# A change to a kernel

A Trainium2 kernel in Tile for eight cores. Each change is traced through the code before it is run; then its result is given, and at the end why.

## The inputs

From the reference program:

~~~python
D_MODEL = 1024
BATCH = 1
SEQ = 1024
DEPTH = 1
CTX_LEN = 256
GRID_W = 64
D_CONV = 1024
CONV_W = 3
N_Q_HEADS = 8
N_KV_HEADS = 2
HEAD_DIM = 128
GROUP = N_Q_HEADS // N_KV_HEADS
ROPE_THETA = 10000.0
D_FF = 2816
Q_BLOCK = 128
EPS = 1e-6
N_MOD = 9
Q_W = N_Q_HEADS * HEAD_DIM
KV_W = N_KV_HEADS * HEAD_DIM
PIECE_WIDTHS = (D_CONV, D_CONV, D_CONV, Q_W, KV_W, KV_W, 2 * D_MODEL)
D_IN = int(sum(PIECE_WIDTHS))
SPLITS = tuple(int(s) for s in np.cumsum(PIECE_WIDTHS)[:-1])
kernel_name = "hybrid_shortconv_gqa_macaron_dit_layer"
_drawn_inputs = setup_float32
def setup_float32(seed: int = 0) -> dict:
    key = jax.random.key(0)
    ks = jax.random.split(key, 24)
    def nrm(k, shape, scale):
        return jax.random.normal(k, shape, jnp.float32) * scale
    def gain(k, shape):
        return 1.0 + 0.1 * jax.random.normal(k, shape, jnp.float32)
    L = DEPTH
    return {
        "x": nrm(ks[0], (BATCH, SEQ, D_MODEL), 1.0),
        "c": nrm(ks[1], (BATCH, D_MODEL), 1.0),
        "ctx": nrm(ks[2], (BATCH, CTX_LEN, D_MODEL), 1.0),
        "c_ctx": nrm(ks[3], (D_MODEL,), 1.0),
        "w_mod": nrm(ks[4], (L, D_MODEL, N_MOD * D_MODEL), 0.5 * D_MODEL ** -0.5),
        "b_mod": nrm(ks[5], (L, N_MOD * D_MODEL), 0.02),
        "norm1_g": gain(ks[6], (L, D_MODEL)),
        "norm2_g": gain(ks[7], (L, D_MODEL)),
        "norm3_g": gain(ks[8], (L, D_MODEL)),
        "ffn1_w_in": nrm(ks[9], (L, D_MODEL, 2 * D_FF), D_MODEL ** -0.5),
        "ffn1_w_out": nrm(ks[10], (L, D_FF, D_MODEL), D_FF ** -0.5),
        "w_in": nrm(ks[11], (L, D_MODEL, D_IN), D_MODEL ** -0.5),
        "conv_w": nrm(ks[12], (L, CONV_W, D_CONV), CONV_W ** -0.5),
        "q_norm_g": gain(ks[13], (L, HEAD_DIM)),
        "k_norm_g": gain(ks[14], (L, HEAD_DIM)),
        "w_branch_conv": nrm(ks[15], (L, D_CONV, D_MODEL), D_CONV ** -0.5),
        "w_branch_attn": nrm(ks[16], (L, Q_W, D_MODEL), Q_W ** -0.5),
        "w_out": nrm(ks[17], (L, D_MODEL, D_MODEL), D_MODEL ** -0.5),
        "ffn2_w_in": nrm(ks[18], (L, D_MODEL, 2 * D_FF), D_MODEL ** -0.5),
        "ffn2_w_out": nrm(ks[19], (L, D_FF, D_MODEL), D_FF ** -0.5),
        "final_g": gain(ks[20], (D_MODEL,)),
    }
def setup_float32(seed=0):
    import zlib
    import numpy as np
    out = dict(_drawn_inputs(seed))
    spreads = {}
    factors = {'ctx': 8.0,
     'c_ctx': 5.192,
     'b_mod': 2.722,
     'norm1_g': 3.453,
     'norm3_g': 4.015,
     'q_norm_g': 8.0,
     'k_norm_g': 8.0}
    for name, (base, spread) in spreads.items():
        noise = np.random.default_rng([zlib.crc32(name.encode()), seed]).standard_normal(out[name].shape)
        drawn = base * np.exp(spread * noise) if base else spread * noise
        out[name] = __import__('jax').numpy.asarray(drawn.astype(out[name].dtype))
    for name, factor in factors.items():
        out[name] = (out[name] * factor).astype(out[name].dtype)
    return out
def setup_inputs():
    return {k: jnp.asarray(v).astype(jnp.bfloat16) for k, v in setup_float32(0).items()}
~~~

## The kernel

This version passes the check below. Parts that the changes do not touch are left out, as marked.

~~~python
from contextlib import ExitStack
import ml_dtypes
import numpy as np
from concourse import mybir, bass
from concourse.libnrt import (
    TRN2_NUM_CORES_PER_NODE,
    PhysicalAddress,
    get_dma_mask_from_physical,
    logical_to_physical_core_id,
)
from concourse.kernels.custom_comms.operand import DstId, remote_transfer
NODE = TRN2_NUM_CORES_PER_NODE
GR = [list(range(8))]
BF = mybir.dt.bfloat16
# ... lines 15 to 19 left out
P = 128
KD = 8
D = 1024
HID = 1408
NJ = 11
# ... lines 25 to 30 stand in the diff
    return {
        "ctx": (None, T4, None),
        "ffn1_w_out": (None, "hbm", None),
        "ffn2_w_out": (None, "hbm", None),
        "conv_w": (None, None, "hbm"),
# ... lines 36 to 43 left out
    same = all(
        logical_to_physical_core_id(l, 0, trn_type="TRN2")
        == logical_to_physical_core_id(l, 1, trn_type="TRN2")
        for l in range(NODE)
    )
    return NODE if same else 4 * NODE
def send(tc, cc, sem, plan, each, barrier_aps, wait_of=None):
    for arm in tc.SwitchCoreId([mybir.EngineType.Pool], n=n_arms()):
# ... lines 52 to 54 left out
        for r, dst, src in plan(me):
            pd = phys_of_rank(arm, r)
            peers.append((get_dma_mask_from_physical(arm.pa.phys, pd), PhysicalAddress.from_phys(pd), dst, src))
        for reach, pa, dst, src in sorted(peers, key=lambda v: v[0].bit_count()):
# ... lines 59 to 63 left out
            transfers.append(
                remote_transfer(
# ... lines 66 to 68 left out
                    src=src,
                    dst=dst,
# ... lines 71 to 80 left out
def exchange(tc, dst, src):
    with tc.collective(replica_groups=GR, alternate_barrier_sems=True, shared_outs=[dst], sems=1) as cc:
        send(tc, cc, cc.sems[0], lambda me: [(me ^ 1, dst, src)], 16, [dst])
        cc.wait_inc(cc.sems[0], 16, acquire=[dst])
def gather16(tc, dst, src):
    with tc.collective(replica_groups=GR, alternate_barrier_sems=True, shared_outs=[dst], sems=1) as cc:
        inc = cc.remote_dma_broadcast_einops(dst, src, remote_sem=cc.sems[0], repeat="R p f -> S (R p) f")
        cc.wait_inc(cc.sems[0], inc, acquire=[dst])
def after(tc, inst, *on):
    for o in on:
        tc.add_manual_dep(
            inst.ins,
            o.ins.name,
            mybir.DependencyInfo(mybir.DependencyClass.Sync, mybir.DependencyReason.DATA),
            reason="weights behind an exchange",
        )
def rope_tables():
# ... lines 98 to 112 left out
    ident = np.eye(128, dtype=np.float32)
# ... lines 114 to 117 left out
def kernel(tc, ins, outs):
# ... lines 119 to 123 left out
    ident_d = nc.inline_tensor(np.stack([ident_np, swap_np], 1).astype(ml_dtypes.bfloat16), name="ident_swap")
# ... lines 125 to 128 left out
    V, S_, G, Tn = nc.vector, nc.scalar, nc.gpsimd, nc.tensor
    E = mybir.EngineType
    with ExitStack() as top:
        pool = top.enter_context(tc.tile_pool(name="main", bufs=1))
        es = top.enter_context(ExitStack())
        pes = top.enter_context(ExitStack())
        early = es.enter_context(tc.tile_pool(name="early", bufs=1))
        pp = pes.enter_context(tc.tile_pool(name="psum", bufs=8, space=bass.MemoryType.PSUM))
        top.enter_context(tc.manual_schedule(engines={E.PE, E.Activation, E.DVE, E.SP}))
        def ps(dt=F32):
            return pp.tile([P, 512] if dt == F32 else [P, 1024], dt, name="ps", tag="ps")
        def preload(name):
            S_.preload_act_table_set(name)
        LNEXP, EXPT, SILU = "natural_log_exp_and_others", "exp_and_others", "silu_and_others"
# ... lines 143 to 151 stand in the diff
        G.dma_start(out=vec2[8:16], in_=ins["norm3_g"][:].rearrange("o (k p) -> (o k) p", p=P))
        G.dma_start(out=vec2[16:28], in_=ins["conv_w"][0].rearrange("j (k p) -> (j k) p", p=P))
        G.dma_start(out=vec2[28:29], in_=ins["q_norm_g"][:, :])
        G.dma_start(out=vec2[29:30], in_=ins["k_norm_g"][:, :])
        ident, swap = idb[:, 0], idb[:, 1]
        ones = pool.tile([P, P], BF, name="ones")
# ... lines 158 to 174 stand in the diff
                d = nc.sync.dma_start(
# ... lines 176 to 183 stand in the diff
                wt = pool.tile([P, nj, D], BF, name=f"{n}_{i}", tag=f"ffn_out_{i}")
                d = nc.sync.dma_start(out=wt[:], in_=ins[name][0][j0 * P : (j0 + nj) * P, :].rearrange("(k p) c -> p k c", p=P))
# ... lines 186 to 192 stand in the diff
        V.tensor_copy(out=vT[:, 0:96], in_=pv[:, 0:96])
        sc = pool.tile([P, KD, 2], BF, name="sc")
        S_.activation(sc[:].rearrange("p k e -> p e k"), vT[:, 0:16].rearrange("p (e k) -> p e k", e=2), ACT.Silu)
        bT = vT[:, 16:88]
        gT = [vT[:, 88:96], vT[:, 96:104], vT[:, 104:112]]
        cw = vT[:, 112:124]
        modT = pool.tile([P, 72, 2], F32, name="modT")
        row = early.tile([2, 256], F32, name="row1")
        rows = early.tile([16, 256], F32, name="rows1")
        row2 = early.tile([2, 896], F32, name="row2")
        rows2 = early.tile([16, 896], F32, name="rows2")
        identf = pool.tile([P, P], F32, name="identf")
# ... lines 205 to 218 stand in the diff
                Tn.transpose(pt[:, j * 16 : (j + 1) * 16], rows_[:, j * P : (j + 1) * P], identf[0:16, 0:16])
            V.tensor_add(
                out=modT[:, first : first + 8 * nblk].rearrange("p (r j) e -> p j r e", j=nblk),
# ... lines 222 to 240 stand in the diff
        tab = pool.tile([P, 2, 256], F32, name="tab")
        nc.sync.dma_start(out=tab[:], in_=tab_d[bass.ds(t, 1)].rearrange("o p c n -> p (o c) n"))
        hmask = pool.tile([P, 2], F32, name="hmask")
        nc.sync.dma_start(out=hmask[:], in_=mask_d[bass.ds(t, 1)].rearrange("o p c -> p (o c)"))
        rstd = pool.tile([P, NT], F32, name="rstd")
        def rstd_act(sums, dst, scale):
            S_.activation(dst, sums, ACT.Ln, bias=epst[:], scale=scale)
            S_.activation(dst, dst, ACT.Exp, scale=-0.5)
# ... lines 249 to 277 stand in the diff
            jj = 0
            for ci, (j0, nj) in enumerate(HCH):
                for j in range(nj):
                    if 2 * n <= 512:
                        pa = ps()
                        A, B = pa[:, 0:n], pa[:, n : 2 * n]
                    else:
# ... lines 285 to 292 stand in the diff
                    jj += 1
# ... lines 294 to 304 stand in the diff
                        Tn.matmul(pm[0:2, 0:448], sc[:, k], wm2[:, k, c0 : c0 + 448], start=k == 0, stop=k == KD - 1)
                    V.tensor_copy(out=row2[:, c0 : c0 + 448], in_=pm[0:2, 0:448])
                gather16(tc, rows2[:], row2[:])
        ffn_in(f1, 0, NT, mod2)
        snd = [pool.tile([P, KD, b - a], BF, name=f"snd{c}") for c, (a, b) in enumerate(CH)]
        rcv = [pool.tile([P, KD, b - a], BF, name=f"rcv{c}") for c, (a, b) in enumerate(CH)]
        PARTS = (((0, 64, 1), (64, 192, 0)), ((192, 322, 0),))
        def f1o_mm(c, d):
            a, b = CH[c]
            pm = ps()
# ... lines 315 to 335 stand in the diff
        a2, b2 = mod_ab(3, 4, 1)
        a3, b3 = mod_ab(6, 7, 2)
        gqk = pool.tile([P, 2], F32, name="gqk")
        V.tensor_scalar(gqk[:, 0:1], vT[:, 124:125], 128.0 ** -0.5, None, ALU.mult)
        V.tensor_copy(out=gqk[:, 1:2], in_=vT[:, 125:126])
# ... lines 341 to 343 left out
        mid = es.enter_context(tc.tile_pool(name="mid", bufs=1, reuse_waits="tile"))
        wb = mid.tile([P, 2, KD, 512], BF, name="wb", tag="wb")
        wo = mid.tile([P, 4, D], BF, name="wo", tag="wo")
        win = ExitStack()
        wpool = win.enter_context(tc.tile_pool(name="win", bufs=1, reuse_waits="tile"))
        wi = {}
        def load_wi(nme, segs, where=wpool, tag=None, shape=None, gate=()):
            tot = sum(g[1] for g in segs)
            wt = where.tile([P, KD, tot], BF, name=f"wi_{nme}", tag=tag or f"wi_{nme}")
            o = 0
            for base, ln in segs:
                d = nc.sync.dma_start(
                    out=wt[:, :, o : o + ln], in_=ins["w_in"][0][:, bass.ds(w * ln + base, ln)].rearrange("(k p) c -> p k c", p=P)
                )
# ... lines 358 to 366 stand in the diff
                ks = slice(4 * h, 4 * h + 4)
                r = V.tensor_add(out=xT[:, ks, a:b], in0=xT[:, ks, a:b], in1=rcv[c][:, ks])
                S_.activation(sq[c][:, ks], xT[:, ks, a:b], ACT.Square)
            return r
        def norm2(c):
            a, b = CH[c]
            pm = ps()
            col_sums(pm, 0, c, b - a)
            rstd_act(pm[:, 0 : b - a], rstd[:, a:b], 1.0 / D)
# ... lines 376 to 392 stand in the diff
            tot = ctx_n + nh * n
            qg = pool.tile([P, 512], BF, name="qg", tag="qg", bufs=2)
            S_.activation(qg[:, 0:tot], pq[:, 0:tot], ACT.Copy, scale=gqk[:, gcol : gcol + 1])
            qs = pool.tile([P, 512], BF, name="qs", tag="qs", bufs=2)
            S_.activation(qs[:, 0:tot], pq[:, 0:tot], ACT.Square)
            def rest():
                pr = ps()
# ... lines 400 to 416 left out
        def kv_part(c):
            a = CH[c][0]
            cn, lt = (64, LT[c]) if c == 0 else (0, LT[c])
            pk = ps()
            for k in range(KD):
                Tn.matmul(pk[:, 0 : cn + P], wi["kv"][:, k, 0:P], h[:, k, a : a + cn + P], start=k == 0, stop=k == KD - 1)
            rest = rope_norm(pk, 1, P, c * P, 1, msg[:, c * P : c * P + P].unsqueeze(1), ctx_n=cn)
            pvv = ps()
            for k in range(KD):
                Tn.matmul(pvv[:, 0:P], h[:, k, lt : lt + P], wi["kv"][:, k, P : 2 * P], start=k == 0, stop=k == KD - 1)
            if c == 0:
                for k in range(KD):
                    Tn.matmul(pvv[:, P : P + 64], wi["kv"][:, k, P : 2 * P], h[:, k, 0:64], start=k == 0, stop=k == KD - 1)
                V.tensor_copy(out=msg[:, 576:640], in_=pvv[:, P : P + 64])
            V.tensor_copy(out=msg[:, 320 + c * P : 448 + c * P], in_=pvv[:, 0:P])
            return rest
        def conv_in(c, ct):
            lt = LT[c]
            m = P if c == 0 else 130
            pc = ps()
            for i, nme in enumerate(("bg", "cg", "vc")):
                for k in range(KD):
                    Tn.matmul(pc[:, i * 130 : i * 130 + m], wi[nme][:, k, ct * P : ct * P + P], h[:, k, lt : lt + m], start=k == 0, stop=k == KD - 1)
            S_.copy(out=bg[:, ct, c * P : c * P + P], in_=pc[:, 0:P])
            cgs = pool.tile([P, 130], BF, name="cgs", tag="cgs", bufs=2)
            S_.copy(out=cgs[:, 0:m], in_=pc[:, 130 : 130 + m])
            V.tensor_mul(out=uw[:, ct, 1 + c * P : 1 + c * P + P], in0=cgs[:, 0:P], in1=pc[:, 260 : 260 + P])
            if c == 1:
                hl = pool.tile([P, 2], F32, name="hl", tag="hl", bufs=2)
# ... lines 446 to 482 stand in the diff
        yown = late.tile([P, 4, 256], BF, name="yown")
        yoth = late.tile([P, 4, 256], BF, name="yoth")
        for cp in range(2):
            py = ps()
            for i in range(2):
                ct = 2 * cp + i
                for j in range(3):
# ... lines 490 to 499 stand in the diff
        for i, nme in enumerate(("w_branch_conv", "w_branch_attn")):
            d = nc.sync.dma_start(out=wb[:, i, 0:4], in_=ins[nme][0][bass.ds(w * 512, 512), :].rearrange("(k p) c -> p k c", p=P))
            if i == 0:
# ... lines 503 to 518 stand in the diff
        mm = [late.tile([P, 4, P], BF, name=f"mm{c}") for c in range(2)]
        v4 = lambda ap: ap.rearrange("p (k n) -> p k n", k=4)
        def scores(u):
            c, hh = divmod(u, 4)
            q = qT[:, hh, c * P : c * P + P]
            s = pS.tile([P, 1536], F32, name="s", tag="s")
            Tn.matmul(s[:, 0:512], q, kvr[:, 0:2, 0:256], start=True, stop=True)
            Tn.matmul(s[:, 512:1024], q, kvr[:, 2:4, 0:256], start=True, stop=True)
            Tn.matmul(s[:, 1024:1280], q, kvr[:, 0:4, 256:320], start=True, stop=True)
            mx = late.tile([P, 1], F32, name="mx", tag="mx", bufs=3)
# ... lines 529 to 535 stand in the diff
        def normalize(pb, sm):
            V.reciprocal(sm[:], sm[:])
            V.tensor_scalar(pb[:], pb[:], sm[:], None, ALU.mult)
        def p_transpose(pb):
            pT = late.tile([P, 10, P], BF, name="pT", tag="pT", bufs=2)
            for g in range(2):
                pt = psf(BF)
                for i in range(5):
                    Tn.transpose(pt[:, i * P : i * P + P], pb[:, (g * 5 + i) * P : (g * 5 + i + 1) * P], ident)
                dst = pT[:, g * 5 : g * 5 + 5].rearrange("p a b -> p (a b)")
                if g == 0:
                    V.tensor_copy(out=dst, in_=pt[:, 0:640])
                else:
                    S_.copy(out=dst, in_=pt[:, 0:640])
            return pT
        def p_v(u, pT):
            c, hh = divmod(u, 4)
            po = psf()
# ... lines 554 to 560 stand in the diff
            pg = psf()
            for ct in range(4):
                for k in range(KD):
                    Tn.matmul(pg[:, ct * P : ct * P + P], wi[nme][:, k, ct * P : ct * P + P], h[:, k, lt : lt + P], start=k == 0, stop=k == KD - 1)
            S_.activation(gt[:, i * 4 : i * 4 + 4, c * P : c * P + P], v4(pg[:]), ACT.Tanh, scale=0.5)
        def branch(c, i, alloc):
            cs = slice(c * P, c * P + P)
            py = alloc()
            for ct in range(4):
                for j in range(KD):
                    if i == 0:
                        src = yown[:, j, cs] if j < 4 else yoth[:, j - 4, cs]
                    else:
                        src = oown[c][:, j] if j < 4 else ooth[c][:, j - 4]
                    Tn.matmul(py[:, ct * P : ct * P + P], wb[:, i, j, ct * P : ct * P + P], src, start=j == 0, stop=j == KD - 1)
# ... lines 576 to 582 stand in the diff
        x2r = [s[:].rearrange("p k n -> p (k n)")[:, 0 : KD * P].rearrange("p (k n) -> p k n", k=KD) for s in rcv]
        def w_out_part(c, hf, alloc):
            pm = alloc()
            for d in range(4):
                dd = hf * 4 + d
                for i in range(4):
                    Tn.matmul(pm[:, d * P : d * P + P], wo[:, i, dd * P : dd * P + P], mm[c][:, i], start=i == 0, stop=i == 3)
            ks = slice(hf * 4, hf * 4 + 4)
            V.tensor_mul(out=x2s[c][:, ks], in0=v4(pm[:]), in1=gate2[:, ks].to_broadcast([P, 4, P]))
# ... lines 592 to 623 stand in the diff
            col_sums(pm, 0, c, P)
# ... lines 625 to 645 stand in the diff
        res = [late.tile([P, D], BF, name=f"res{c}") for c in range(2)]
        junk = pool.tile([P, D], BF, name="junk", tag="tmp2")
        def x2_rows(c):
            lt = LT[c]
            for hf in range(2):
# ... lines 651 to 657 stand in the diff
            lt = LT[c]
            for hf in range(2):
                hs = slice(hf * 512, hf * 512 + 512)
                pm = ps()
                for i in range(NJ):
                    Tn.matmul(pm[:], h1[:, i, lt : lt + P], f2o(i)[:, hs], start=i == 0, stop=i == NJ - 1)
# ... lines 664 to 679 stand in the diff
                        return []
# ... lines 681 to 705 stand in the diff
~~~

## The check

Each version is built for the chip and then run in the instruction-level simulator with its race detector on. The run must end, and the outputs must be finite and agree with the reference within bounds. A version can fail by a data race, a semaphore race, a deadlock, NaN or inf, wrong values, a read of memory that it has not written, or a refusal by the build. The simulator fills memory that was never written with NaN and refuses most reads of bytes that still belong to an earlier tile. Tile gives a tile its slot at its first write; tiles of one tag take their slots in the order in which the code first writes them, while other ready work may be reordered; a deadlock over slots is found when the kernel is built.

## Change 1, to the kernel above

~~~diff
--- before.py
+++ after.py
@@ -25,6 +25,7 @@
 EPS = 1e-6
 NT = 322
 CH = ((0, 192), (192, 322))
+KO = (0, 2, 1, 3, 4, 6, 5, 7)
 LT = (64, 192)
 HCH = ((0, 2), (2, 3), (5, 3), (8, 3))
 def input_shard_spec():
@@ -143,9 +144,9 @@
         vec = early.tile([96, P], BF, name="vec")
         vec2 = early.tile([30, P], BF, name="vec2")
         idb = pool.tile([P, 2, P], BF, name="idb")
+        S_.dma_start(out=idb[:], in_=ident_d[:])
         S_.dma_start(out=vec[0:8], in_=ins["c"][:].rearrange("o (k p) -> (o k) p", p=P))
         S_.dma_start(out=vec[8:16], in_=ins["c_ctx"][:].rearrange("(k p) -> k p", p=P))
-        S_.dma_start(out=idb[:], in_=ident_d[:])
         S_.dma_start(out=vec[16:88], in_=ins["b_mod"][:].rearrange("o (k p) -> (o k) p", p=P))
         S_.dma_start(out=vec[88:96], in_=ins["norm1_g"][:].rearrange("o (k p) -> (o k) p", p=P))
         G.dma_start(out=vec2[0:8], in_=ins["norm2_g"][:].rearrange("o (k p) -> (o k) p", p=P))
@@ -158,17 +159,26 @@
         V.memset(ones[:], 1.0)
         epst = pool.tile([P, 1], F32, name="epst")
         V.memset(epst[:], EPS)
+        st = pool.tile([P, 4], F32, name="st")
+        V.memset(st[:], 1.0)
+        warm = pool.tile([P, 256], BF, name="warm")
+        V.memset(warm[:], 0.0)
+        def warm_up(n):
+            for _ in range(n):
+                Tn.matmul(wps[:, 0:256], warm[:, 0:P], warm[:], start=True, stop=True)
+        wps = ps()
+        warm_up(24)
         wm1 = early.tile([P, KD, 256], BF, name="wm1")
         nc.sync.dma_start(out=wm1[:], in_=ins["w_mod"][0][:, bass.ds(pid * 256, 256)].rearrange("(k p) c -> p k c", p=P))
         xl = [pool.tile([P, D], BF, name=f"xl{i}", tag=f"tmp{i}") for i in range(2)]
         xc = pool.tile([64, D], BF, name="xc", tag="tmp2")
         xh = pool.tile([2, D], BF, name="xh", tag="tmp3")
         nc.sync.dma_start(out=xl[0][:], in_=ins["x"][0][bass.ds(t * 256, 128), :])
+        nc.sync.dma_start(out=xl[1][:], in_=ins["x"][0][bass.ds(t * 256 + 128, 128), :])
         nc.sync.dma_start(out=xc[:], in_=ins["ctx"][0])
-        nc.sync.dma_start(out=xl[1][:], in_=ins["x"][0][bass.ds(t * 256 + 128, 128), :])
         nc.sync.dma_start(out=xh[0:1], in_=ins["x"][0][bass.ds((t * 256 + 1023) % 1024, 1), :])
         nc.sync.dma_start(out=xh[1:2], in_=ins["x"][0][bass.ds((t * 256 + 256) % 1024, 1), :])
-        def load_ffn_in(name, n, ci, gate=()):
+        def load_ffn_in(name, n, ci, gate=(), gate_b=(), throttle=False):
             j0, nj = HCH[ci]
             wt = pool.tile([P, 2, KD, nj * P], BF, name=f"{n}_{ci}", tag=f"ffn_in_{ci}")
             for ab in range(2):
@@ -176,8 +186,13 @@
                     out=wt[:, ab],
                     in_=ins[name][0][:, bass.ds(w * HID + (ab * 2 * HID + j0 * P), nj * P)].rearrange("(k p) c -> p k c", p=P),
                 )
-                after(tc, d, *gate)
+                after(tc, d, *(gate if ab == 0 else gate_b or gate))
+                if throttle:
+                    if len(chain) >= 2:
+                        after(tc, d, chain[-2])
+                    chain.append(d)
             return wt
+        chain = []
         def load_ffn_out(name, n, gate=()):
             tiles = []
             for i, (j0, nj) in enumerate(((0, 6), (6, 5))):
@@ -186,7 +201,6 @@
                 after(tc, d, *gate)
                 tiles.append(wt)
             return lambda i: tiles[0][:, i] if i < 6 else tiles[1][:, i - 6]
-        f1 = [load_ffn_in("ffn1_w_in", "f1", 0)]
         vT = pool.tile([P, 126], F32, name="vT")
         pv = ps(BF)
         Tn.transpose(pv[:, 0:96], vec[:], ident[0:96, 0:96])
@@ -205,14 +219,11 @@
         xT = pool.tile([P, KD, NT], F32, name="xT")
         hT = pool.tile([P, KD, NT], BF, name="hT")
         sq = [pool.tile([P, KD, b - a], BF, name=f"sq{c}") for c, (a, b) in enumerate(CH)]
-        def x_in(src, rows_, off, chunk):
+        def x_in(src, rows_, off):
             pt = ps(BF)
             for k in range(KD):
                 Tn.transpose(pt[:, k * P : k * P + rows_], src[0:rows_, k * P : (k + 1) * P], ident[0:rows_, 0:rows_])
-            pv_ = pt[:].rearrange("p (k n) -> p k n", n=P)[:, :, 0:rows_]
-            V.tensor_copy(out=xT[:, :, off : off + rows_], in_=pv_)
-            o = off - CH[chunk][0]
-            S_.activation(sq[chunk][:, :, o : o + rows_], pv_, ACT.Square)
+            V.tensor_copy(out=xT[:, :, off : off + rows_], in_=pt[:].rearrange("p (k n) -> p k n", n=P)[:, :, 0:rows_])
         def mod_finish(rows_, nblk, first):
             pt = ps()
             for j in range(nblk):
@@ -222,19 +233,24 @@
                 in0=pt[:, 0 : nblk * 16].rearrange("p (j r e) -> p j r e", j=nblk, e=2),
                 in1=bT[:, first : first + 8 * nblk].rearrange("p (r j) -> p j r", j=nblk).unsqueeze(3).to_broadcast([P, nblk, 8, 2]),
             )
+        preload(LNEXP)
+        SRC = ((xl[0], P, 64, "snd0"), (xl[1], P, 192, "snd1"), (xc, 64, 0, "rcv0"), (xh, 2, 320, "rcv1"))
+        xs = [pool.tile([r, D], BF, name=f"xs{i}", tag=tg) for i, (_, r, _, tg) in enumerate(SRC)]
         pm = ps()
         for k in range(KD):
             Tn.matmul(pm[0:2, 0:256], sc[:, k], wm1[:, k], start=k == 0, stop=k == KD - 1)
-        row_ready = V.tensor_copy(out=row[:], in_=pm[0:2, 0:256])
+        warm_up(8)
+        S_.activation(xs[0][:], xl[0][:], ACT.Square, accum_out=st[:, 0:1])
+        for i in (1, 2):
+            V.tensor_tensor_reduce(
+                xs[i][:], SRC[i][0][:], SRC[i][0][:], 1.0, 0.0, ALU.mult, ALU.add, accum_out=st[0 : SRC[i][1], i : i + 1]
+            )
+        row_ready = S_.copy(out=row[:], in_=pm[0:2, 0:256])
         gather16(tc, rows[:], row[:])
-        V.tensor_copy(out=identf[:], in_=ident)
-        x_in(xl[0], P, 64, 0)
-        x_in(xc, 64, 0, 0)
-        x_in(xl[1], P, 192, 1)
-        x_in(xh, 2, 320, 1)
-        preload(LNEXP)
+        S_.activation(xs[3][:], xh[:], ACT.Square, accum_out=st[0:2, 3:4])
+        f1 = [load_ffn_in("ffn1_w_in", "f1", 0, gate_b=(row_ready,))]
         for ci in range(1, 4):
-            f1.append(load_ffn_in("ffn1_w_in", "f1", ci, (row_ready,) if ci == 1 else ()))
+            f1.append(load_ffn_in("ffn1_w_in", "f1", ci))
         wm2 = early.tile([P, KD, 896], BF, name="wm2")
         nc.sync.dma_start(out=wm2[:], in_=ins["w_mod"][0][:, bass.ds(2048 + pid * 896, 896)].rearrange("(k p) c -> p k c", p=P))
         f1o = load_ffn_out("ffn1_w_out", "f1o")
@@ -249,29 +265,41 @@
         def col_sums(pm, o, c, n):
             for k in range(KD):
                 Tn.matmul(pm[:, o : o + n], ones[:], sq[c][:, k, 0:n], start=k == 0, stop=k == KD - 1)
-        pm = ps()
-        for c, (a, b) in enumerate(CH):
-            col_sums(pm, a, c, b - a)
-        rstd_act(pm[:, 0:NT], rstd[:], 1.0 / D)
+        rstd_act(st[:], st[:], 1.0 / D)
+        preload(SILU)
+        V.tensor_copy(out=identf[:], in_=ident)
+        hp = [ps(BF) for _ in range(4)]
+        for i, (src, r, off, _) in enumerate(SRC):
+            V.tensor_scalar(xs[i][:], src[:], st[0:r, i : i + 1], None, ALU.mult)
+            for k in range(KD):
+                o = (k % 2) * 512 + off
+                Tn.transpose(hp[k // 2][:, o : o + r], xs[i][:, k * P : (k + 1) * P], ident[0:r, 0:r])
         def xhat(lo, hi):
             for h in range(2):
                 ks = slice(4 * h, 4 * h + 4)
                 V.tensor_mul(out=hT[:, ks, lo:hi], in0=xT[:, ks, lo:hi], in1=rstd[:, lo:hi].unsqueeze(1).to_broadcast([P, 4, hi - lo]))
-        def affine(a, b, parts):
-            for k in range(KD):
+        def affine(a, b, parts, on_act=(2, 4, 7)):
+            for k in KO:
                 for lo, hi, e in parts:
-                    V.tensor_scalar(hT[:, k, lo:hi], hT[:, k, lo:hi], a[:, k, e : e + 1], b[:, k, e : e + 1], ALU.mult, ALU.add)
+                    if k in on_act:
+                        S_.activation(hT[:, k, lo:hi], hT[:, k, lo:hi], ACT.Identity, scale=a[:, k, e : e + 1], bias=b[:, k, e : e + 1])
+                    else:
+                        V.tensor_scalar(hT[:, k, lo:hi], hT[:, k, lo:hi], a[:, k, e : e + 1], b[:, k, e : e + 1], ALU.mult, ALU.add)
         def mod_ab(sh, scl, gi):
             a = pool.tile([P, KD, 2], F32, name=f"modA{sh}")
             V.scalar_tensor_tensor(
                 a[:], modT[:, scl * 8 : scl * 8 + 8], 1.0, gT[gi].unsqueeze(2).to_broadcast([P, KD, 2]), ALU.add, ALU.mult
             )
             return a, modT[:, sh * 8 : sh * 8 + 8]
-        preload(SILU)
-        xhat(0, NT)
         mod_finish(rows, 2, 0)
         a1, b1 = mod_ab(0, 1, 0)
-        affine(a1, b1, ((0, 64, 1), (64, NT, 0)))
+        for k in range(KD):
+            for lo, hi, e in ((64, NT, 0), (0, 64, 1)):
+                src = hp[k // 2][:, (k % 2) * 512 + lo : (k % 2) * 512 + hi]
+                if k // 2 % 2 == 0:
+                    V.tensor_scalar(hT[:, k, lo:hi], src, a1[:, k, e : e + 1], b1[:, k, e : e + 1], ALU.mult, ALU.add)
+                else:
+                    S_.activation(hT[:, k, lo:hi], src, ACT.Identity, scale=a1[:, k, e : e + 1], bias=b1[:, k, e : e + 1])
         h1 = pool.tile([P, NJ, NT], BF, name="h1")
         def ffn_in(tiles, lo, hi, hook=None):
             n = hi - lo
@@ -285,8 +313,8 @@
                         pa, pb = ps(), ps()
                         A, B = pa[:, 0:n], pb[:, 0:n]
                     for ab, dst in enumerate((A, B)):
-                        for k in range(KD):
-                            Tn.matmul(dst, tiles[ci][:, ab, k, j * P : (j + 1) * P], hT[:, k, lo:hi], start=k == 0, stop=k == KD - 1)
+                        for i, k in enumerate(KO):
+                            Tn.matmul(dst, tiles[ci][:, ab, k, j * P : (j + 1) * P], hT[:, k, lo:hi], start=i == 0, stop=i == KD - 1)
                     sl = pool.tile([P, NT], BF, name="sl", tag="sl", bufs=2)
                     S_.activation(sl[:, 0:n], A, ACT.Silu)
                     V.tensor_mul(out=h1[:, j0 + j, lo:hi], in0=sl[:, 0:n], in1=B)
@@ -294,11 +322,13 @@
                     if hook:
                         hook(jj)
         def mod2(jj):
-            if jj == 2:
+            if jj <= 4:
+                x_in(*SRC[jj - 1][0:3])
+            if jj == 5:
                 pv = ps(BF)
                 Tn.transpose(pv[:, 0:30], vec2[:], ident[0:30, 0:30])
                 V.tensor_copy(out=vT[:, 96:126], in_=pv[:, 0:30])
-            if jj == 9:
+            if jj == 7:
                 for c0 in (0, 448):
                     pm = ps()
                     for k in range(KD):
@@ -315,21 +345,25 @@
             for i in range(NJ):
                 Tn.matmul(pm[:, 0 : b - a], f1o(i)[:, d * P : (d + 1) * P], h1[:, i, a:b], start=i == 0, stop=i == NJ - 1)
             return pm
-        def f1o_out(c, d, pm):
+        def f1o_out(c, d, pm, act):
+            a = CH[c][0]
+            for lo, hi, e in PARTS[c]:
+                dst, g = snd[c][:, d, lo - a : hi - a], gate1[:, d, e : e + 1]
+                if act:
+                    S_.activation(dst, pm[:, lo - a : hi - a], ACT.Copy, scale=g)
+                else:
+                    V.tensor_scalar(dst, pm[:, lo - a : hi - a], g, None, ALU.mult)
+        def x1_own(c):
             a, b = CH[c]
-            for lo, hi, e in PARTS[c]:
-                S_.activation(snd[c][:, d, lo - a : hi - a], pm[:, lo - a : hi - a], ACT.Copy, scale=gate1[:, d, e : e + 1])
-                V.scalar_tensor_tensor(xT[:, d, lo:hi], pm[:, lo - a : hi - a], gate1[:, d, e : e + 1], xT[:, d, lo:hi], ALU.mult, ALU.add)
-        held = [f1o_mm(0, d) for d in range(4)]
+            V.tensor_add(out=xT[:, :, a:b], in0=xT[:, :, a:b], in1=snd[c][:])
         mod_finish(rows2, 7, 16)
         gate1 = pool.tile([P, KD, 2], F32, name="gate1")
         V.tensor_scalar(gate1[:], modT[:, 16:24], 0.5, None, ALU.mult)
-        for d in range(4):
-            f1o_out(0, d, held[d])
-        for d in range(4, 8):
-            f1o_out(0, d, f1o_mm(0, d))
         preload(LNEXP)
-        exchange(tc, rcv[0][:], snd[0][:])
+        for d in range(8):
+            f1o_out(1, d, f1o_mm(1, d), d % 2)
+        exchange(tc, rcv[1][:], snd[1][:])
+        x1_own(1)
         es.close()
         gate2 = pool.tile([P, KD, 1], F32, name="gate2")
         V.tensor_scalar(gate2[:], modT[:, 40:48, 0:1], 0.5, None, ALU.mult)
@@ -358,9 +392,10 @@
                 after(tc, d, *gate)
                 o += ln
             wi[nme] = wt
-        load_wi("kv", ((4096, 128), (4352, 128)))
         load_wi("bg", ((0, 512),))
         load_wi("cg", ((1024, 512),))
+        load_wi("vc", ((2048, 512),))
+        load_wi("kv", ((4096, 128), (4352, 128)))
         def x1_add(c):
             a, b = CH[c]
             for h in range(2):
@@ -376,17 +411,19 @@
             xhat(a, b)
             affine(a2, b2, PARTS[c])
         for d in range(8):
-            f1o_out(1, d, f1o_mm(1, d))
-            if d == 5:
-                got0 = x1_add(0)
-        exchange(tc, rcv[1][:], snd[1][:])
-        load_wi("vc", ((2048, 512),), gate=(got0,))
-        norm2(0)
-        qT = pool.tile([P, 4, 256], BF, name="qT")
+            f1o_out(0, d, f1o_mm(0, d), d % 2 or d > 4)
+            if d == 2:
+                got1 = x1_add(1)
+            if d == 4:
+                norm2(1)
+        exchange(tc, rcv[0][:], snd[0][:])
+        x1_own(0)
+        load_wi("q", ((3072, 512),), gate=(got1,))
+        qT = pool.tile([P, 4, 256], BF, name="qT", tag="qT")
         msg = pool.tile([P, 640], BF, name="msg")
         kvr = pool.tile([P, 4, 640], BF, name="kvr")
         uw = pool.tile([P, 4, 258], BF, name="uw")
-        bg = pool.tile([P, 4, 256], BF, name="bg")
+        bg = pool.tile([P, 4, 256], BF, name="bg", tag="bg")
         gt = pool.tile([P, 8, 256], BF, name="gt")
         h = hT
         def rope_norm(pq, nh, n, tok, gcol, dst, ctx_n=0):
@@ -446,37 +483,36 @@
                 V.tensor_mul(out=hl[:], in0=cgs[:, P : P + 2], in1=pc[:, 260 + P : 262 + P])
                 V.tensor_mul(out=uw[:, ct, 0:1], in0=hl[:, 0:1], in1=hmask[:, 0:1])
                 V.tensor_mul(out=uw[:, ct, 257:258], in0=hl[:, 1:2], in1=hmask[:, 1:2])
-        def q_part(hp):
+        def q_part(c):
+            lt = LT[c]
             pq = ps()
-            for i in range(2):
-                hh = 2 * hp + i
+            for hh in range(4):
                 for k in range(KD):
-                    Tn.matmul(pq[:, i * 256 : i * 256 + 256], wi["q"][:, k, hh * P : hh * P + P], h[:, k, 64:320], start=k == 0, stop=k == KD - 1)
-            return rope_norm(pq, 2, 256, 0, 0, qT[:, 2 * hp : 2 * hp + 2, :])
+                    Tn.matmul(pq[:, hh * P : hh * P + P], wi["q"][:, k, hh * P : hh * P + P], h[:, k, lt : lt + P], start=k == 0, stop=k == KD - 1)
+            return rope_norm(pq, 4, P, c * P, 0, qT[:, :, c * P : c * P + P])
+        conv_in(1, 0)
+        conv_in(1, 1)
+        got0 = x1_add(0)
+        load_wi("gc", ((4608, 512),), where=pool, tag="ffn_out_0", gate=(got0,))
+        load_wi("ga", ((5632, 512),), where=pool, tag="ffn_out_1")
+        conv_in(1, 2)
+        conv_in(1, 3)
+        norm2(0)
+        rk1 = kv_part(1)
+        rq1 = q_part(1)
+        rk1()
         rk0 = kv_part(0)
+        rq1()
         conv_in(0, 0)
         rk0()
-        got1 = x1_add(1)
-        load_wi("q", ((3072, 512),), gate=(got1,))
-        load_wi("gc", ((4608, 512),), where=pool, tag="ffn_out_0")
-        load_wi("ga", ((5632, 512),), where=pool, tag="ffn_out_1")
-        conv_in(0, 1)
-        norm2(1)
-        conv_in(0, 2)
-        conv_in(0, 3)
-        rk1 = kv_part(1)
-        conv_in(1, 0)
-        rk1()
         with tc.collective(replica_groups=GR, alternate_barrier_sems=True, shared_outs=[kvr[:]], sems=1) as cc:
             send(tc, cc, cc.sems[0], lambda me: [(2 * tt + me % 2, kvr[:, me // 2], msg[:]) for tt in range(4)], 4, [kvr[:]])
             cc.wait_inc(cc.sems[0], 16, acquire=[kvr[:]])
-        conv_in(1, 1)
+        conv_in(0, 1)
         rq0 = q_part(0)
-        conv_in(1, 2)
+        conv_in(0, 2)
         rq0()
-        rq1 = q_part(1)
-        conv_in(1, 3)
-        rq1()
+        conv_in(0, 3)
         preload(EXPT)
         win.close()
         late = es.enter_context(tc.tile_pool(name="late", bufs=1, reuse_waits="tile"))
@@ -490,10 +526,16 @@
                     Tn.matmul(py[:, i * 256 : i * 256 + 256], diag[:, j * 4 + ct], uw[:, ct, j : j + 256], start=j == 0, stop=j == 2)
             V.tensor_mul(out=yown[:, 2 * cp : 2 * cp + 2], in0=bg[:, 2 * cp : 2 * cp + 2], in1=py[:].rearrange("p (a n) -> p a n", a=2))
         exchange(tc, yoth[:], yown[:])
+        aps = ExitStack()
+        pes.close()
+        pS = aps.enter_context(tc.tile_pool(name="psS", bufs=2, space=bass.MemoryType.PSUM, reuse_waits="tile"))
+        pF = aps.enter_context(tc.tile_pool(name="psF", bufs=2, space=bass.MemoryType.PSUM, reuse_waits="tile"))
+        def psf(dt=F32):
+            return pF.tile([P, 512] if dt == F32 else [P, 1024], dt, name="pf", tag="pf")
         vtx = late.tile([P, 4, 64], BF, name="vtx")
         vcx = late.tile([P, 2, P], BF, name="vcx")
         kv_got = V.tensor_copy(out=vtx[:], in_=kvr[:, :, 576:640])
-        pt = ps(BF)
+        pt = psf(BF)
         for i in range(2):
             Tn.transpose(pt[:, i * P : i * P + P], vtx[:, 2 * i : 2 * i + 2].rearrange("p a b -> p (a b)"), ident)
         V.tensor_copy(out=vcx[:].rearrange("p a b -> p (a b)"), in_=pt[:, 0:256])
@@ -503,16 +545,10 @@
                 after(tc, d, kv_got)
             nc.sync.dma_start(out=wb[:, i, 4:8], in_=ins[nme][0][bass.ds(ow * 512, 512), :].rearrange("(k p) c -> p k c", p=P))
         nc.sync.dma_start(out=wo[:], in_=ins["w_out"][0].rearrange("(k p) c -> p k c", p=P))
-        f2 = [load_ffn_in("ffn2_w_in", "f2", ci) for ci in range(4)]
+        f2 = [load_ffn_in("ffn2_w_in", "f2", ci, throttle=True) for ci in range(4)]
         f2o = load_ffn_out("ffn2_w_out", "f2o")
         fgb = pool.tile([P, D], BF, name="fgb", tag="tmp3")
         nc.sync.dma_start(out=fgb[:], in_=ins["final_g"][:].unsqueeze(0).to_broadcast([P, D]))
-        pes.close()
-        aps = ExitStack()
-        pS = aps.enter_context(tc.tile_pool(name="psS", bufs=2, space=bass.MemoryType.PSUM, reuse_waits="tile"))
-        pF = aps.enter_context(tc.tile_pool(name="psF", bufs=2, space=bass.MemoryType.PSUM, reuse_waits="tile"))
-        def psf(dt=F32):
-            return pF.tile([P, 512] if dt == F32 else [P, 1024], dt, name="pf", tag="pf")
         oown = [late.tile([P, 4, P], BF, name=f"oown{c}") for c in range(2)]
         ooth = [late.tile([P, 4, P], BF, name=f"ooth{c}") for c in range(2)]
         m1 = [late.tile([P, 4, P], F32, name=f"m1{c}") for c in range(2)]
@@ -529,7 +565,7 @@
             V.tensor_reduce(mx[:], s[:, 0:1280], AX.X, ALU.max, negate=True)
             return s, mx
         def soft(s, mx):
-            pb = late.tile([P, 1280], BF, name="pb", tag="pb", bufs=2)
+            pb = late.tile([P, 1280], BF, name="pb", tag="pb", bufs=3)
             sm = late.tile([P, 1], F32, name="sm", tag="sm", bufs=3)
             S_.activation(pb[:], s[:, 0:1280], ACT.Exp, bias=mx[:], accum_out=sm[:])
             return pb, sm
@@ -554,7 +590,7 @@
             for i in range(10):
                 vt = kvr[:, i // 2, 320 + (i % 2) * P : 448 + (i % 2) * P] if i < 8 else vcx[:, i - 8]
                 Tn.matmul(po[:, 0:P], vt, pT[:, i], start=i == 0, stop=i == 9)
-            V.tensor_copy(out=oown[c][:, hh], in_=po[:, 0:P])
+            S_.copy(out=oown[c][:, hh], in_=po[:, 0:P])
         def gate_part(c, i):
             lt = LT[c]
             nme = ("gc", "ga")[i]
@@ -576,7 +612,7 @@
             if i == 0:
                 V.scalar_tensor_tensor(m1[c][:], gt[:, 0:4, cs], 1.0, v4(py[:]), ALU.add, ALU.mult)
             else:
-                m2 = late.tile([P, 4, P], F32, name="m2", tag="m2")
+                m2 = pool.tile([P, 4, P], F32, name="m2", tag="tmp2")
                 V.scalar_tensor_tensor(m2[:], gt[:, 4:8, cs], 1.0, v4(py[:]), ALU.add, ALU.mult)
                 V.tensor_add(out=mm[c][:], in0=m1[c][:], in1=m2[:])
         x2s = [s[:].rearrange("p k n -> p (k n)")[:, 0 : KD * P].rearrange("p (k n) -> p k n", k=KD) for s in snd]
@@ -592,32 +628,39 @@
             if hf == 1:
                 exchange(tc, x2r[c], x2s[c])
                 V.tensor_add(out=xT[:, :, LT[c] : LT[c] + P], in0=xT[:, :, LT[c] : LT[c] + P], in1=x2s[c])
-        fill = [
-            lambda: gate_part(0, 0), lambda: gate_part(1, 0), lambda: branch(0, 0, psf), lambda: gate_part(0, 1),
-            lambda: gate_part(1, 1), lambda: branch(1, 0, psf), lambda: branch(0, 1, psf),
-            lambda: (w_out_part(0, 0, psf), w_out_part(0, 1, psf)),
-        ]
-        nxt = scores(0)
-        for u in range(8):
-            s, mx = nxt
-            pb, sm = soft(s, mx)
-            if u < 7:
-                nxt = scores(u + 1)
-            normalize(pb, sm)
-            pT = p_transpose(pb)
-            fill[u]()
-            p_v(u, pT)
-            if u % 4 == 3:
-                exchange(tc, ooth[u // 4][:], oown[u // 4][:])
-        preload(LNEXP)
-        aps.close()
-        pp = es.enter_context(tc.tile_pool(name="psum2", bufs=8, space=bass.MemoryType.PSUM, reuse_waits="tile"))
         def x2_add(c):
             lt = LT[c]
             for hf in range(2):
                 ks = slice(4 * hf, 4 * hf + 4)
                 V.tensor_add(out=xT[:, ks, lt : lt + P], in0=xT[:, ks, lt : lt + P], in1=x2r[c][:, ks])
                 S_.activation(sq[c][:, ks, 0:P], xT[:, ks, lt : lt + P], ACT.Square)
+        fill = {
+            0: lambda: gate_part(0, 0), 1: lambda: gate_part(0, 1), 2: lambda: (branch(0, 0, psf), preload(LNEXP)),
+            4: lambda: branch(1, 0, psf), 5: lambda: branch(0, 1, psf),
+            6: lambda: (w_out_part(0, 0, psf), w_out_part(0, 1, psf)), 7: lambda: x2_add(0),
+        }
+        s0 = scores(0)
+        gate_part(1, 0)
+        p0 = soft(*s0)
+        s1 = scores(1)
+        normalize(*p0)
+        gate_part(1, 1)
+        p1 = soft(*s1)
+        for u in range(8):
+            pT = p_transpose(p0[0])
+            if u < 7:
+                normalize(*p1)
+            if u < 6:
+                s2 = scores(u + 2)
+                p2 = soft(*s2)
+            if u in fill:
+                fill[u]()
+            p_v(u, pT)
+            if u % 4 == 3:
+                exchange(tc, ooth[u // 4][:], oown[u // 4][:])
+            p0, p1 = p1, p2
+        aps.close()
+        pp = es.enter_context(tc.tile_pool(name="psum2", bufs=8, space=bass.MemoryType.PSUM, reuse_waits="tile"))
         def norm3(c):
             lt = LT[c]
             pm = ps()
@@ -625,21 +668,18 @@
             rstd_act(pm[:, 0:P], rstd[:, lt : lt + P], 1.0 / D)
             xhat(lt, lt + P)
             affine(a3, b3, ((lt, lt + P, 0),))
-        x2_add(0)
-        branch(1, 1, ps)
-        for hf in range(2):
-            w_out_part(1, hf, ps)
         norm3(0)
         preload(SILU)
         g3row = [pool.tile([P, 512], F32, name=f"g3row{i}", tag=f"tmp{i}") for i in range(2)]
-        for hf in range(2):
-            pg = ps()
-            for k in range(4):
-                kk = hf * 4 + k
-                bc = late.tile([P, P], F32, name="bc", tag="bc", bufs=2)
-                V.tensor_scalar(bc[:], modT[:, 64 + kk, 0:1].to_broadcast([P, P]), 0.5, None, ALU.mult)
-                Tn.transpose(pg[:, k * P : k * P + P], bc[:], identf[:])
-            V.tensor_copy(out=g3row[hf][:], in_=pg[:])
+        def g3_rows():
+            for hf in range(2):
+                pg = ps()
+                for k in range(4):
+                    kk = hf * 4 + k
+                    bc = late.tile([P, P], F32, name="bc", tag="bc", bufs=2)
+                    V.tensor_scalar(bc[:], modT[:, 64 + kk, 0:1].to_broadcast([P, P]), 0.5, None, ALU.mult)
+                    Tn.transpose(pg[:, k * P : k * P + P], bc[:], identf[:])
+                V.tensor_copy(out=g3row[hf][:], in_=pg[:])
         x2tok = mid.tile([P, 2, D], F32, name="x2tok", tag="wo")
         gat = mid.tile([P, 2, 3, D], BF, name="gat", tag="wb")
         G.memset(gat[:], 0.0)
@@ -651,7 +691,7 @@
                 pt = ps()
                 for k in range(4):
                     Tn.transpose(pt[:, k * P : k * P + P], xT[:, hf * 4 + k, lt : lt + P], identf[:])
-                V.tensor_copy(out=x2tok[:, c, hf * 512 : hf * 512 + 512], in_=pt[:])
+                S_.copy(out=x2tok[:, c, hf * 512 : hf * 512 + 512], in_=pt[:])
         fs = [[late.tile([P, 512], BF, name=f"fs{c}{hf}") for hf in range(2)] for c in range(2)]
         fr = [[late.tile([P, 512], BF, name=f"fr{c}{hf}") for hf in range(2)] for c in range(2)]
         def ffn2_out(c):
@@ -664,16 +704,22 @@
                 V.tensor_mul(out=fs[c][hf][:], in0=pm[:], in1=g3row[hf][:])
                 exchange(tc, fr[c][hf][:], fs[c][hf][:])
                 V.tensor_add(out=x2tok[:, c, hs], in0=x2tok[:, c, hs], in1=fs[c][hf][:])
-        def finish(c):
-            ss = late.tile([P, 3], F32, name=f"ss{c}")
+        yf = [pool.tile([P, 512], F32, name=f"yf{i}", tag=("bg", "qT")[i]) for i in range(2)]
+        ss = [late.tile([P, 3], F32, name=f"ss{c}") for c in range(2)]
+        def finish_1(c):
             for hf in range(2):
                 hs = slice(hf * 512, hf * 512 + 512)
                 V.tensor_add(out=x2tok[:, c, hs], in0=x2tok[:, c, hs], in1=fr[c][hf][:])
-                S_.activation(junk[:, hs], x2tok[:, c, hs], ACT.Square, accum_out=ss[:, hf : hf + 1])
-            V.tensor_add(out=ss[:, 2:3], in0=ss[:, 0:1], in1=ss[:, 1:2])
-            rstd_act(ss[:, 2:3], ss[:, 2:3], 1.0 / D)
-            V.scalar_tensor_tensor(res[c][:], x2tok[:, c], ss[:, 2:3], fgb[:], ALU.mult, ALU.mult)
-            nc.sync.dma_start(out=out[0][c * P : c * P + P, :], in_=res[c][:])
+                S_.activation(junk[:, hs], x2tok[:, c, hs], ACT.Square, accum_out=ss[c][:, hf : hf + 1])
+        def finish_2(c):
+            for hf in range(2):
+                hs = slice(hf * 512, hf * 512 + 512)
+                V.tensor_mul(out=yf[hf][:], in0=x2tok[:, c, hs], in1=fgb[:, hs])
+            V.tensor_add(out=ss[c][:, 2:3], in0=ss[c][:, 0:1], in1=ss[c][:, 1:2])
+            rstd_act(ss[c][:, 2:3], ss[c][:, 2:3], 1.0 / D)
+            V.tensor_scalar(res[c][:, 0:512], yf[0][:], ss[c][:, 2:3], None, ALU.mult)
+            S_.activation(res[c][:, 640:1024], yf[1][:, 128:512], ACT.Copy, scale=ss[c][:, 2:3])
+            V.tensor_scalar(res[c][:, 512:640], yf[1][:, 0:128], ss[c][:, 2:3], None, ALU.mult)
             with tc.collective(replica_groups=GR, alternate_barrier_sems=True, shared_outs=[gat[:, c]], sems=1) as cc:
                 def plan(me):
                     if me < 2:
@@ -681,25 +727,33 @@
                     rs = slice(64 * (me % 2), 64 * (me % 2) + 64)
                     return [(0, gat[rs, c, me // 2 - 1], res[c][rs])]
                 send(tc, cc, cc.sems[0], plan, 8, [gat[:, c]], wait_of=lambda me: (48 if me == 0 else 0, [gat[:, c]]))
+            nc.sync.dma_start(out=out[0][c * P : c * P + P, :], in_=res[c][:])
             nc.sync.dma_start(out=out[0].rearrange("(t c p) d -> c p t d", t=4, c=2)[c][:, 1:4], in_=gat[:, c])
         def hook(jj):
+            if jj == 1:
+                g3_rows()
+            if jj == 2:
+                x2_rows(0)
             if jj == 3:
+                branch(1, 1, ps)
+            if jj == 5:
+                for hf in range(2):
+                    w_out_part(1, hf, ps)
+            if jj == 9:
                 x2_add(1)
-            if jj == 4:
-                preload(LNEXP)
-                norm3(1)
-                preload(SILU)
-            if jj == 6:
-                x2_rows(0)
-                x2_rows(1)
         ffn_in(f2, LT[0], LT[0] + P, hook)
+        preload(LNEXP)
+        norm3(1)
+        preload(SILU)
         ffn2_out(0)
         def hook2(jj):
+            if jj == 3:
+                x2_rows(1)
             if jj == 4:
-                preload(LNEXP)
-                finish(0)
-                preload(SILU)
+                finish_1(0)
         ffn_in(f2, LT[1], LT[1] + P, hook2)
         preload(LNEXP)
+        finish_2(0)
         ffn2_out(1)
-        finish(1)
+        finish_1(1)
+        finish_2(1)
~~~

### Trace

1. The hunks in order.
   - `KO` is added.
   - The `idb` load moves earlier.
   - `st`, `warm`, `wps` and `warm_up` are added, and the `xl`/`xc` loads are reordered.
   - `load_ffn_in` gains `gate_b`, `throttle` and `chain`.
   - `x_in` loses its squares. Token sums go into `st`, and `xs` sits on tags `snd0`, `snd1`, `rcv0`, `rcv1`.
   - Four `hp` banks feed the first affine.
   - `affine` is split over two engines, and the hooks in `mod2` change.
   - Chunk 1 leaves before chunk 0, with `x1_own` added.
   - The projection order changes, and `q_part` goes by chunk.
   - `pes.close()` moves up.
   - `pb` gets three buffers, and `m2` goes to tag `tmp2`.
   - The attention loop is rewritten.
   - `branch(1, 1, ps)`, `w_out_part(1, hf)` and `x2_rows` move into `hook`.
   - `finish` splits in two, with `yf` on tags `bg` and `qT`.

2. Does `warm_up` read unwritten bytes or starve PSUM? `V.memset(warm[:], 0.0)` precedes it. `wps` takes one of eight slots, and each matmul is start and stop at once. Then `pv` takes one, `pm` one, `hp` four and the `pt` of `mod_finish` one, so eight slots suffice even with none returned. That closes by count.

3. Is all of `st` defined for `rstd_act(st[:], st[:], 1.0 / D)`? `V.memset(st[:], 1.0)` fills the rows that the 64-row and 2-row sums leave. The sums write columns 0 to 3 for 128, 128, 64 and 2 rows. The result is finite.

4. Do the `hp` reads cover `hT`? For each k the transposes write columns 64–191, 192–319, 0–63 and 320–321 of a 512-wide half. The affine reads 64:322 and 0:64. VectorE reads hp[0] and hp[2] while ScalarE reads hp[1] and hp[3]. The Trainium skill says that two engines on one bank and quadrant at once collide; these banks differ. Closed.

5. Is `sq` or `rstd` read before it is written, now that `x_in` no longer fills `sq`? `x1_add(c)` writes both halves of `sq[c]`, `col_sums` follows, and `rstd_act` writes `rstd[:, a:b]` ahead of `xhat(a, b)`. Closed. `xs` and the later `snd`/`rcv` fit their tags: 2048 bytes against 3072 and 2080.

6. Projections. `norm2(1)` precedes `conv_in(1, 0)`, and `norm2(0)` precedes `kv_part(0)`. With `qg` at two buffers the order is rk1, rq1 made, `rk1()`, rk0 made, `rq1()`, `rk0()`, rq0 made. At most two are open. `q_part` fills 4 × 128 = 512 columns of one bank. The inside of `rest` is left out.

7. Attention, by trips.
   - Before the loop, p0 and p1 are heads 0 and 1, with head 0 normalized.
   - u=0: transposes 0, normalizes 1, makes s2 in the slot that head 0 gave back, and `pb` takes its third buffer.
   - u=3: transposes 3, normalizes 4, makes head 5, sends `ooth[0]`.
   - u=5: makes head 7, then `branch(0, 1, psf)` reads `ooth[0]`.
   - u=6: normalizes 7.
   - u=7: transposes 7 with no normalize.

   Each head is normalized once. The last Tanh is at u=1, before `preload(LNEXP)` at u=2. Closed.

8. Space. Printed main tiles rounded to 32 bytes come to about 143,232, `mid` to 24,576 and `late` to about 41,728, together 209,536 of about 208 KiB. The tiles of the left-out lines (`diag` and the inside of `rest`) are not included, so the total cannot be formed. The growth is about 1,056 bytes: `warm` 512, `st` 32, `pb` 2560 less `m2` 2048. This stays a minor doubt.

9. Tag `tmp2`: `junk` is declared before the `m2` of `branch(1, 1, ps)`. A slot is taken at first write. That `m2` is written at jj=3 of the first `ffn_in(f2, ...)`, and `junk` in `finish_1(0)` during the second. Order holds.

10. Tag `wo`: `x2tok = mid.tile([P, 2, D], F32, name="x2tok", tag="wo")` shares one slot (`bufs=1`) with `wo`. Who writes `x2tok` first? Now `x2_rows(0)` at `if jj == 2:`, by `S_.copy(out=x2tok[:, c, hf * 512 : hf * 512 + 512], in_=pt[:])`. Who reads `wo` last? `w_out_part(1, hf)` at `if jj == 5:`, by `Tn.matmul(pm[...], wo[:, i, dd * P : dd * P + P], mm[c][:, i], ...)`. Before the change, `w_out_part(1, hf)` stood ahead of `ffn_in(f2, LT[0], ...)`, so `wo` was finished first. Now the new tenant's first write comes three trips before the old tenant's last read.

11. Can that ScalarE copy be put off? The kernel opens `tc.manual_schedule(engines={E.PE, E.Activation, E.DVE, E.SP})`, which keeps these four engines in written order. Following the chain:
    - ScalarE stops at the `x2tok` copy until `wo` is released, that is until the jj=5 matmuls end.
    - The Silu of jj=3 (`S_.activation(sl[:, 0:n], A, ACT.Silu)`) stands behind that copy.
    - VectorE's `V.tensor_mul(out=h1[...], in0=sl[:, 0:n], in1=B)` of jj=3 waits for that Silu.
    - The VectorE writes in `branch(1, 1, ps)`, ending in `V.tensor_add(out=mm[c][:], ...)`, stand behind that multiply.
    - The jj=5 matmuls need `mm[1]`.

    The copy waits for matmuls that wait, through VectorE, for work behind the copy. Free PSUM slots do not help, since the missing value is `mm[1]`.

12. Tag `wb`: `G.memset(gat[:], 0.0)` also now precedes the last reads of `wb` in `branch(1, 1, ps)`. GpSimd is not among the manual engines, so that memset may be placed after other ready work. By itself this need not block.

13. The tail. `finish_2` writes `res` columns 0–511, 512–639 and 640–1023, the whole row. `yf` fits: 2048 bytes on `bg` and on `qT`, both last read earlier. `x2_rows(1)` at jj=3 of `hook2` precedes `ffn2_out(1)`. Nothing further fails.

14. Weighing: the cycle over the slot of `wo` holds on every schedule that keeps the manual engines in written order, and a slot deadlock is met when the kernel is built, before any value is computed. Space is the lesser risk. The forecast is a deadlock at the first write of `x2tok`.

Verdict before the run: it deadlocks (chance of passing: 9 in 100).

### Result

The version deadlocked.

~~~text
concourse.bass_interp.DeadlockException: Deadlock detected!
Tile x2tok_5670 (needed by I-5761, InstTensorCopy from kernel.py::694) is waiting for a slot of tag 'wo' of pool 'mid' (bufs=1); all of that tag's slots are held by wo_1265.
If the tiles on a line above must be live at the same time, raise bufs= for their tag or give some of them another tag.
Core 0, ins I-5767, InstTensorCopy from kernel.py::694 deadlocked waiting for instruction I-5761, InstTensorCopy from kernel.py::694 to start in instruction I-5767
Core 0, ins I-5786, InstActivation from kernel.py::319 deadlocked waiting for instruction I-5767, InstTensorCopy from kernel.py::694 to start in instruction I-5786
Core 0, ins I-5787, InstTensorTensor from kernel.py::320 deadlocked waiting for instruction I-5786, InstActivation from kernel.py::319 to complete in instruction I-5787
Core 0, ins I-5822, InstTensorScalarPtr from kernel.py::616 deadlocked waiting for instruction I-5787, InstTensorTensor from kernel.py::320 to start in instruction I-5822
Core 0, ins I-5823, InstTensorTensor from kernel.py::617 deadlocked waiting for instruction I-5822, InstTensorScalarPtr from kernel.py::616 to complete in instruction I-5823
Core 0, ins I-5842, InstActivation from kernel.py::319 deadlocked waiting for instruction I-5786, InstActivation from kernel.py::319 to start in instruction I-5842
Core 0, ins I-5843, InstTensorTensor from kernel.py::320 deadlocked waiting for instruction I-5842, InstActivation from kernel.py::319 to complete in instruction I-5843
Core 0, ins I-5843, InstTensorTensor from kernel.py::320 deadlocked waiting for instruction I-5823, InstTensorTensor from kernel.py::617 to start in instruction I-5843
Core 0, ins I-5862, InstActivation from kernel.py::319 deadlocked waiting for instruction I-5842, InstActivation from kernel.py::319 to start in instruction I-5862
Core 0, ins I-5863, InstTensorTensor from kernels/tile_own_09c0ff1
~~~

## Trying a fix

Steps 10 and 11 found it: I-5761, line 694, is the `x2tok` copy needing tag `wo`, held by `wo_1265`; lines 319 and 320 are the Silu and multiply, 616 and 617 the `branch` writes. The message is cut. Step 12's memset has the same early placement.

~~~diff
--- before.py
+++ after.py
@@ -683,5 +683,4 @@
         x2tok = mid.tile([P, 2, D], F32, name="x2tok", tag="wo")
         gat = mid.tile([P, 2, 3, D], BF, name="gat", tag="wb")
-        G.memset(gat[:], 0.0)
         res = [late.tile([P, D], BF, name=f"res{c}") for c in range(2)]
         junk = pool.tile([P, D], BF, name="junk", tag="tmp2")
@@ -733,6 +732,4 @@
             if jj == 1:
                 g3_rows()
-            if jj == 2:
-                x2_rows(0)
             if jj == 3:
                 branch(1, 1, ps)
@@ -740,4 +737,7 @@
                 for hf in range(2):
                     w_out_part(1, hf, ps)
+                G.memset(gat[:], 0.0)
+            if jj == 6:
+                x2_rows(0)
             if jj == 9:
                 x2_add(1)
~~~

At jj=6 every read of `wo` stands ahead of the `x2tok` copy, and the moved memset follows the last read of `wb` yet precedes `finish_2(0)`. `x2_add(0)` already ran at u=7, and `ffn2_out(0)` still comes later. No bytes or PSUM slots are added. The build stopped at this deadlock, so a race or wrong value elsewhere in the large change may still be hidden; that is the main remaining risk. Chance of passing: 77 in 100.

The patched version passed the check.

The pass confirms that the named deadlock is gone and that no second fault shows in the check; the patched version was not run on a chip. Placing `x2_rows(0)` at `jj == 6` cures the cycle over `wo`. It gives up the `jj == 2` placement, which the change wanted, and keeps the rest. The moved `G.memset(gat[:], 0.0)` follows the last reads of `wb`, but no run tested that hunk alone.

## Why change 1 failed

With `bufs=1`, a tag's next tile can be written only after every use of the tile that holds the slot, so none of those uses may itself wait, through the engines kept in written order, for work that stands behind that write. The rule comes from the check's statement on slots and from `tc.manual_schedule(...)`. Before the change, `w_out_part(1, hf, ps)` stood ahead of `ffn_in(f2, LT[0], ...)`, with `x2_rows(0)` inside it.

On a chip. The build stops while the instructions are being ordered, so no program exists and nothing reaches a chip.

The trace in hindsight. The forecast of a deadlock was right, and steps 10 and 11 decided it.

One item of step 1 is false: `x2_rows` does not move into `hook`, since both of its calls already stood there at `jj == 6`. The change moves `x2_rows(0)` up to `jj == 2` and `x2_rows(1)` out to `hook2`, as steps 10 and 13 have it. In step 7 the words "sends `ooth[0]`" are loose: `oown[0]` is sent and the partner's `ooth[0]` receives it. Neither touches the forecast.

Step 8 could not include left-out tiles, and step 6 could not see inside `rest`. The pass of the patched version settles the space doubt, since the patch adds no tile. It does not settle step 12: the patched version also moves `G.memset(gat[:], 0.0)` behind the last reads of `wb`.

To carry over. When work is moved under a manual schedule, list each single-buffer tag whose old tile is still read after the new tile's first write in the code. Check that no such read waits, through the ordered engines, for anything behind that write; placing the write after the last such read is enough.
